# A change to a kernel

A Trainium2 kernel in raw Bass. Each change is traced through the code before it is run; then its result is given, and at the end why.

## The inputs

From the reference program:

~~~python
D_MODEL = 1024
BATCH = 1
SEQ = 1024
DEPTH = 1
DEC_BATCH = 8
DEC_SEQ = 4
PAST_LEN = 2048
PAGE_SIZE = 128
NORM_EPS = 1e-6
SSD_D_INNER = D_MODEL
SSD_HEAD_DIM = 64
SSD_N_HEADS = SSD_D_INNER // SSD_HEAD_DIM
SSD_N_GROUPS = 4
SSD_D_STATE = 128
SSD_CONV = 4
SSD_CHUNK = 128
SSD_CONV_DIM = SSD_D_INNER + 2 * SSD_N_GROUPS * SSD_D_STATE
ATT_WINDOWS = (128, 512, 2048)
ATT_DILATIONS = (1, 4, 16)
ATT_N_GROUPS = 3
ATT_HEADS = 8
ATT_HEAD_DIM = 64
ATT_WIDTH = ATT_HEADS * ATT_HEAD_DIM
ROPE_DIM = ATT_HEAD_DIM // 4
ROPE_THETA = 500000.0
MEM_LEN = 256
MEM_HEADS = 4
MEM_HEAD_DIM = 128
MEM_WIDTH = MEM_HEADS * MEM_HEAD_DIM
N_BRANCHES = 3
IN_SIZES = (SSD_D_INNER, SSD_CONV_DIM, SSD_N_HEADS, ATT_N_GROUPS * 3 * ATT_WIDTH, ATT_WIDTH, MEM_WIDTH, MEM_WIDTH, N_BRANCHES * D_MODEL)
D_IN_PROJ = sum(IN_SIZES)
NEG_INF = -1e30
kernel_name = 'hybrid_ssd_dilated_attn_decoder_step'
~~~

The reference program's inputs, by name, type and shape:

~~~text
x_prompt: float32 [1, 1024, 1024]
x_sample: float32 [8, 4, 1024]
mem_prompt: float32 [1, 256, 1024]
cache_win128_kv: float32 [8, 128, 2, 8, 64]
cache_win512_kv: float32 [8, 512, 2, 8, 64]
cache_win2048_kv: float32 [8, 2048, 2, 8, 64]
cache_mem_kv: float32 [8, 256, 2, 4, 128]
state_conv: float32 [8, 3, 2048]
state_ssm: float32 [8, 16, 64, 128]
norm_in_w: float32 [1024]
w_in: float32 [1024, 12304]
conv_w: float32 [4, 2048]
conv_b: float32 [2048]
dt_bias: float32 [16]
a_log: float32 [16]
d_skip: float32 [16]
ssd_norm_w: float32 [1024]
mem_norm_w: float32 [1024]
w_mem_kv: float32 [1024, 1024]
w_br_ssd: float32 [1024, 1024]
w_br_att: float32 [512, 1024]
w_br_mem: float32 [512, 1024]
w_out: float32 [1024, 1024]
norm_f_w: float32 [1024]
~~~

## The kernel

This version passes the check below. Parts that the changes do not touch are left out, as marked.

~~~python
from contextlib import ExitStack
import numpy as np
import concourse.bass as bass
from concourse import mybir
F32 = mybir.dt.float32
F32R = mybir.dt.float32r
ALU = mybir.AluOpType
ACT = mybir.ActivationFunctionType
AX = mybir.AxisListType.X
P = 128
D = 1024
KT8 = D // P
SEQ = 1024
NB = SEQ // P
BS, TS = 8, 4
NS = BS * TS
TOK = SEQ + NS
MEM = 256
HEADS, HD = 8, 64
AW = HEADS * HD
MH, MD = 4, 128
GROUPS = ((128, 1), (512, 4), (2048, 16))
NG = len(GROUPS)
# ... lines 24 to 33 left out
CW = 256
THIRD = TOK // 3
# ... lines 36 to 38 left out
NFT = 48
FT_XBC, FT_GATE, FT_QMEM, FT_ZMEM = 0, 16, 40, 44
def constants():
    i = np.arange(P)
    ident = (i[:, None] == i[None, :]).astype(np.float32)
# ... lines 44 to 66 left out
    new = []
# ... lines 68 to 80 left out
    at, offset = {}, 0
    for name, a in parts.items():
        at[name] = (offset, offset + a.shape[1])
        offset += a.shape[1]
    return np.ascontiguousarray(np.concatenate(list(parts.values()), 1), dtype=np.float32), at
CONST, CONST_AT = constants()
# ... lines 87 to 91 left out
PASSES = ((1, 4),)
# ... lines 93 to 95 left out
def plan():
# ... lines 97 to 121 left out
    units = []
# ... lines 123 to 184 left out
    for g in range(NG):
        for h in range(2):
            qkv = [chunk(k, (g, h), "w_in", C_QKV + g * 3 * AW + j * AW + CW * h) for j, k in enumerate("qkv")]
# ... lines 188 to 203 left out
    def gate_steps(k):
        steps = []
        for n in take(k):
            steps += [[s] for s in project(n) + [("split", n)]]
        return steps
    steps = gate_steps(N_SAMPLE_FILL)
    side = [[]] * 7
# ... lines 211 to 218 stand in the diff
        weight += 1
        if weight >= 4:
            side.append(group)
            group, weight = [], 0
    side += [group + [("skey", len(sets))], [("ssoft", 0)], [], [], [("ssoft", 1)], [], [], [("ssoft", 2)], [], []]
    sval = []
    for n in range(len(values)):
# ... lines 226 to 228 left out
    side += [sum(sval[i:i + 8], []) for i in range(0, len(sval), 8)]
    sched += spread(side, steps)
    steps = gate_steps(1)
    for i, x in enumerate([[("sod", 15)], [("soT", 5)], [("sout", 2)], [], [("ssd_setup",)], [("tail",)], [("ssd_dA",)]]):
        sched += x + steps[i]
    core = []
# ... lines 235 to 273 left out
    for s in [s for s in sched if s[0] == "split" and ("low", s[1]) not in sched]:
        i = sched.index(s)
        later = [k for k in range(i + 1, min(i + 16, len(sched))) if sched[k][0] == "pv" or sched[k][0] == "ssd" and sched[k][2] == 3]
        at = (later[0] if later else i) + 1
        sched.insert(at + (sched[at][0] == "turn" if at < len(sched) else 0), ("low", s[1]))
    return chunks, sched, units, sets, values, part_end
def build_program(nc, io, outs):
    chunks, sched, units, sets, values, part_end = plan()
# ... lines 282 to 333 left out
    o_use, o_count = {}, 0
# ... lines 335 to 355 left out
    with ExitStack() as ctx:
        def sem(name):
            return ctx.enter_context(nc.semaphore(name))
        def sb(stack, name, shape, dt=F32):
            return stack.enter_context(nc.sbuf_tensor(name, shape, dt))
        def dram(name, shape):
            return nc.dram_tensor(name, shape, F32, kind="Internal").ap()
        featT = dram("feat_T", [NFT, P, TOK])
        zrow = dram("z_rows", [TOK, D])
        zarow = dram("z_att_rows", [TOK, AW])
        qkv_s = dram("qkv_sample", [2, NS, NG * 3 * AW])
# ... lines 367 to 370 left out
        bank = [ctx.enter_context(nc.psum_tensor(f"bank{i}", [P, 512], F32)) for i in range(8)]
        con = sb(ctx, "con", [P, NCONST])
        def table(name):
            a, b = CONST_AT[name]
            return con[:, a:b]
# ... lines 376 to 423 left out
        area = ExitStack()
# ... lines 425 to 430 left out
        Vm = sb(area, "Vm", [P, 2, MH * MD])
        area.close()
        area = ExitStack()
        qmem = sb(area, "qmem", [P, MH, TOK])
        zmem = sb(area, "zmem", [P, MH, TOK])
        sb(area, "below_fraw_b", [P, 11 * D - 2 * MH * TOK])
        fraw_b = sb(area, "fraw_b", [P, 3 + SEQ + BS * (TS + 3)])
        area.close()
        area = ExitStack()
        QT = sb(area, "QT", [P, 4, SEQ])
        KTt = sb(area, "KT", [P, 4, SEQ])
        V = sb(area, "V", [P, NB, AW])
        area.close()
        area = ExitStack()
        mo = sb(area, "mo", [P, 2, NG, OROW])
        mz = sb(area, "mz", [P, 2, AW])
        macc = sb(area, "macc", [P, 2, AW])
        mtmp = sb(area, "mtmp", [P, AW])
        mst = sb(area, "mst", [P, 2, AW])
        mw = sb(area, "mw", [P, 128])
        area.close()
        NRING = 6
        area = ExitStack()
        sumrow = sb(area, "sumrow", [P, NG * 256 + 2 * NG * (P + NS)])
# ... lines 455 to 473 stand in the diff
        sb(area, "above_v_low", [P, NG * 256 + 2 * NG * (P + NS) + 2 * P - 3 * AW])
        v_high = sb(area, "v_high", [P, 4, AW], F32R)
        sb(area, "above_v_high", [P, 128 + 4 * AW + NS + 8 * NS + AW])
        vS_r = sb(area, "vS_r", [NG * NS, 3, AW], F32R)
        area.close()
        area = ExitStack()
# ... lines 480 to 492 left out
        area = ExitStack()
# ... lines 494 to 499 left out
        area = ExitStack()
# ... lines 501 to 514 left out
        sTn = obuf[0:NS, :, :].rearrange("p a c -> p (a c)")[:, 0:NG * 256].rearrange("p (g n) -> p g n", g=NG)
# ... lines 516 to 549 left out
        s_ptA = sem("s_ptA")
        s_ptD = sem("s_ptD")
        s_pv = sem("s_pv")
        s_o = sem("s_o")
# ... lines 554 to 583 left out
        def perm_out(i, dst):
            old, new = PASSES[i]
# ... lines 586 to 588 left out
        def perm_in(i, src):
            old, new = PASSES[i]
# ... lines 591 to 593 left out
        def third_parts(u, j):
            lo, hi = THIRD * j, THIRD * j + THIRD
# ... lines 596 to 609 left out
        def qz_stored(eng):
            for j in range(2):
                eng.wait_ge(s_fst[j], 16 * n_qz // 2)
# ... lines 613 to 696 left out
        s_mgd = sem("s_mgd")
        s_mge = sem("s_mge")
        s_mgl = [sem(f"s_mgl{i}") for i in range(2)]
        s_mgm = sem("s_mgm")
        s_mgs = [sem(f"s_mgs{i}") for i in range(2)]
        s_mgt = sem("s_mgt")
# ... lines 703 to 712 left out
        s_add = sem("s_add")
# ... lines 714 to 719 left out
        s_qsh = sem("s_qsh")
        s_qsl = sem("s_qsl")
# ... lines 722 to 731 left out
        s_snc = sem("s_snc")
        s_snp = sem("s_snp")
        s_so = sem("s_so")
        s_sost = sem("s_sost")
        s_sp = sem("s_sp")
        s_spz = sem("s_spz")
        s_sqc = sem("s_sqc")
        s_sqt = sem("s_sqt")
# ... lines 740 to 848 left out
        def merge_free(eng):
            eng.wait_ge(s_pv, len(units))
        def late_free(eng):
            eng.wait_ge(s_sost, 32 * (NG + 1))
# ... lines 853 to 859 left out
        def _(sp):
# ... lines 861 to 863 left out
            def load_gate(ft, br):
                sp.dma_start(gate1[:, br, :], featT[FT_GATE + 8 * (br + 1) + ft]).then_inc(s_g1[br], 16)
            for s in sched:
# ... lines 867 to 880 left out
                elif s[0] in ("load0", "split"):
# ... lines 882 to 886 left out
                    for i, src in enumerate(wsrc(n)):
                        sp.dma_start(w_raw[:, 4 * i:4 * i + 4, :], src).then_inc(s_w, 16)
                elif s[0] == "merge":
                    b = s[1]
                    if b == 0:
                        wait_row_stores(sp, s)
                        sp.wait_ge(s_pv, len(units))
                    if b >= 2:
                        sp.wait_ge(s_mgd, b - 1)
# ... lines 896 to 928 stand in the diff
                            sp.wait_ge(s_km, key_prod[old][0] + 1)
                        elif old < len(sets):
                            sp.wait_ge(s_skt, turn_no[old] + 1)
                        else:
                            sp.wait_ge(s_vl, old - len(sets) + 2)
                    if kind == "mem":
                        src = io["cache_mem_kv"][b, P * g:P * g + P, kv].rearrange("n h d -> n (h d)")
# ... lines 936 to 940 left out
                    sp.dma_start(kvring[:, q % NRING, :], src).then_inc(s_kv[q % NRING], 16)
# ... lines 942 to 971 left out
                elif s[0] == "p2" and s[3] == 0:
# ... lines 973 to 979 left out
                    sp.dma_start(gate2[:, :], featT[FT_GATE + ft]).then_inc(s_g2, 16)
                    sp.dma_start(acc2[:, :], accT[ft]).then_inc(s_g2, 16)
                elif s == ("ssd", 0, 0) or s[0] == "ssd" and s[2] == 3 and s[1] < NB:
# ... lines 983 to 987 left out
                    if c < NB:
                        sp.dma_start(xc[:, :, :], featT[0:16, :, P * c:P * c + P].rearrange("f p n -> p f n")).then_inc(s_xc, 16)
                    else:
                        sp.dma_start(xcs, featT[0:16, :, SEQ:].rearrange("f p n -> p f n")).then_inc(s_xc, 16)
# ... lines 992 to 1009 left out
                elif s[0] == "out":
# ... lines 1011 to 1017 left out
                    c0 = CW * chunks[n][1]
# ... lines 1019 to 1022 left out
        def _(pool):
# ... lines 1024 to 1031 left out
            for s in sched:
                if s[0] == "tok":
# ... lines 1034 to 1045 left out
                    else:
# ... lines 1047 to 1055 left out
                        if kind == "mk":
                            pool.dma_start(outs[5].rearrange("a t s h d -> (a t) s (h d)")[P * t:P * t + P, 0, CW * detail:CW * detail + CW], row).then_inc(st, 16)
# ... lines 1058 to 1062 left out
                        elif t == NB:
                            g, half = detail
                            j = "qkv".index(kind)
                            c0 = (g * 3 + j) * AW + CW * half
                            pool.dma_start(qkv_s.rearrange("a n c -> (a n) c")[:, c0:c0 + CW], row[0:2 * NS, :]).then_inc(st, 16)
# ... lines 1068 to 1071 left out
                elif s[0] == "feat" and s[3] == 2:
# ... lines 1073 to 1075 left out
                    if is_conv[(s[1], s[2])]:
                        c = conv_no[(s[1], s[2])]
                        fraw = fraw_of(c)
                        pool.dma_start(tailT[ft, :, 0:3], fraw[:, SEQ:SEQ + 3]).then_inc(s_tail[c % 2], 16)
                        pool.dma_start(tailT[ft, :, 3:35].rearrange("p (b t) -> p b t", t=TS),
                                       fraw[:, 3 + SEQ:].rearrange("p (b t) -> p b t", t=TS + 3)[:, :, 3:]).then_inc(s_tail[c % 2], 16)
                    elif ft >= FT_QMEM:
                        pool.dma_start(featT[ft, :, SEQ:], kept(ft)[:, SEQ:]).then_inc(s_fst[k % 2], 16)
                    else:
                        pool.dma_start(featT[ft], fstage[:, k % 2, :]).then_inc(s_fst[k % 2], 16)
                elif s[0] == "silu":
                    k = feat_no[(s[1], s[2])]
                    pool.wait_ge(s_silu, conv_no[(s[1], s[2])] + 1)
                    pool.dma_start(featT[chunks[s[1]][1] + s[2]], fstage[:, k % 2, :]).then_inc(s_fst[k % 2], 16)
                elif s[0] == "pv":
                    a = s[1]
                    u = units[a]
                    o = o_use[a]
                    if u[0] == "mem":
                        pool.wait_ge(s_o, o + 1)
                        pool.dma_start(yT[12:16, :, P * u[1]:P * u[1] + P].rearrange("h p n -> p h n"),
                                       obuf[:, o % 2, 0:512].rearrange("p (h n) -> p h n", h=MH)).then_inc(s_ost[o % 2], 16)
                    else:
                        pool.wait_ge(s_o, o + 1)
# ... lines 1100 to 1105 left out
                        else:
                            dsts = [(0, P, cols.rearrange("(i r) c -> r i c", r=8)[b])]
                        for p0, np_, dst in dsts:
                            pool.dma_start(dst, obuf[p0:p0 + np_, o % 2, 0:HROW]).then_inc(s_ost[o % 2], 16)
                elif s[0] == "mturn":
                    b = s[1]
                    pool.wait_ge(s_mge, b + 1)
# ... lines 1113 to 1123 stand in the diff
                    for i in range(2):
                        pool.dma_start(yT[8 + 4 * i:12 + 4 * i, :, SEQ:].rearrange("h p n -> p h n"), ysam[:, i, :, :]).then_inc(s_sost, 16)
                elif s[0] == "p1" and s[3] == 1 and s[4] == 2:
                    ft = chunks[s[1]][1] + s[2]
                    pool.wait_ge(s_p1, ft + 1)
                    pool.dma_start(accT[ft], acc_of(ft)[:, :]).then_inc(s_p1st[ft % 2], 16)
                elif s[0] == "ssd" and s[2] == 0:
# ... lines 1131 to 1138 left out
                    nc.gpsimd.tensor_tensor(skip[0:m, :].rearrange("p (h d) -> p h d", h=SH), xtok[0:m, :].rearrange("p (h d) -> p h d", h=SH),
                                            hrow[0:m, 2, :].unsqueeze(2).broadcast_to([m, SH, SP]), ALU.mult).then_inc(s_pool, 1)
# ... lines 1141 to 1164 left out
                elif s[0] == "tail":
                    pool.wait_ge(s_tle, 4)
                    pool.dma_start(outs[6][0], Lflat[0:3, :]).then_inc(s_tls, 16)
                    for b in range(BS):
                        pool.dma_start(outs[11][b], Lflat[4 + 4 * b:7 + 4 * b, :]).then_inc(s_tls, 16)
                elif s[0] == "out" and chunks[s[1]][1] == 3:
                    t = s[2]
                    pool.wait_ge(s_xn, n_norm + NB + 1 + t + 1)
                    if t < NB:
                        pool.dma_start(outs[0][0, P * t:P * t + P], orows[:, t, :]).then_inc(s_y, 16)
                    else:
                        pool.dma_start(outs[1].rearrange("b t d -> (b t) d"), orows[0:NS, t, :]).then_inc(s_y, 16)
# ... lines 1177 to 1184 left out
        def _(act):
            nchain = [0]
            def link(ins):
                nchain[0] += 1
                ins.then_inc(s_act, 1)
                act.wait_ge(s_act, nchain[0])
            def split_hi(n):
# ... lines 1192 to 1194 left out
                act.activation(w_hi[:, n % 2, :, :], w_raw[:, :, :], ACT.Copy).then_inc(s_whi, 1)
            def value_hi(n):
# ... lines 1197 to 1200 left out
                act.activation(v_hi(n), kvring[:, q % NRING, :], ACT.Copy).then_inc(s_vh, 1)
            for s in sched:
# ... lines 1203 to 1214 left out
                elif s[0] == "norm_h":
# ... lines 1216 to 1218 left out
                    for q in range(2):
                        src = bank[3 + 2 * (i % 2) + q][:, :].rearrange("p (k n) -> p k n", k=4)[:, :, 0:m]
                        act.activation(norm_dst(i, True, q), src, ACT.Copy).then_inc(s_hhi, 1)
# ... lines 1222 to 1225 left out
                elif s[0] == "dt_w":
                    act.wait_ge(s_par, 32)
                    act.activation(wdt[:, :, 0, :], wdt_raw[:, :, :], ACT.Copy).then_inc(s_dte, 1)
# ... lines 1229 to 1238 left out
                elif s[0] == "mem_out" or s[0] == "tok" and chunks[s[1]][0] not in ("mk", "mv"):
# ... lines 1240 to 1248 left out
                    elif kind == "v" and t < NB:
                        g, half = detail
                        dst = V[:, t, CW * half:CW * half + CW]
                        if t == 0:
                            if (g, half) == (0, 0):
                                act.wait_ge(s_o, n_mem)
# ... lines 1255 to 1267 left out
                elif s[0] == "feat":
# ... lines 1269 to 1287 left out
                    if conv:
                        fraw = fraw_of(conv_no[(n, f)])
                        if j < 2:
                            act.activation(fraw[:, 3 + THIRD * j:3 + THIRD * j + THIRD], psum, ACT.Copy).then_inc(s_pjev, 1)
                        else:
                            k0 = SEQ - 2 * THIRD
                            act.activation(fraw[:, 3 + 2 * THIRD:3 + SEQ], psum[:, 0:k0], ACT.Copy)
                            act.activation(fraw[:, 3 + SEQ:].rearrange("p (b t) -> p b t", t=TS + 3)[:, :, 3:],
                                           psum[:, k0:].rearrange("p (b t) -> p b t", t=TS), ACT.Copy).then_inc(s_pjev, 1)
# ... lines 1297 to 1302 left out
                elif s[0] == "perm":
# ... lines 1304 to 1309 left out
                    for j, (dst, src) in enumerate(perm_pairs(hTw, 0, 6, fwide[:, 0, :])):
# ... lines 1311 to 1313 left out
                        act.activation(dst[:, SEQ:], src[:, SEQ:], ACT.Copy).then_inc(s_prmh, 1)
# ... lines 1315 to 1333 left out
                elif s[0] == "ptrans":
# ... lines 1335 to 1339 left out
                    act.activation(softT[:, a % 2, 0:2, 0:kb, :],
                                   bank[5][:, 0:2 * kb * P].rearrange("p (h k n) -> p h k n", h=2, k=kb), ACT.Copy).then_inc(s_ptA, 1)
                elif s[0] == "merge":
                    b = s[1]
                    act.wait_ge(s_mgm, b + 1)
                    act.activation(mw[:, 32:56], mw[:, 0:24], ACT.Exp, scale=HD ** -0.5).then_inc(s_mgx, 1)
                elif s[0] == "mturn":
                    b = s[1]
                    act.wait_ge(s_mgt, b + 1)
                    if b >= 2:
# ... lines 1350 to 1365 stand in the diff
                    if v >= 2:
                        act.wait_ge(s_sks, v - 1)
                    act.activation(kset[:, v % 2, :, :], bank[5 + v % 2][:, :].rearrange("p (i n) -> p i n", i=4), ACT.Copy).then_inc(s_skA, 1)
                elif s == ("ssoft", 0):
                    act.wait_ge(s_sks, n_turns)
                    act.activation(sT[:, 0, :], bank[7][:, 256:512], ACT.Copy)
                    act.activation(mS, bank[7][:, 0:256], ACT.Copy).then_inc(s_sa, 1)
                    act.activation(vS_r[:, 1, :], vS[:, 0, :], ACT.Copy).then_inc(s_vh, 1)
# ... lines 1374 to 1382 left out
                elif s == ("ssoft", 2):
                    for half in range(2):
# ... lines 1385 to 1388 left out
                        hb = slice(4 * half, 4 * half + 4)
# ... lines 1390 to 1396 left out
                    act.activation(mP[:, :, :, 0:16], bank[7][:, 256:512].rearrange("p (k b r) -> p k b r", k=2, b=BS), ACT.Copy).then_inc(s_sc5, 1)
# ... lines 1398 to 1415 left out
                elif s[0] == "ya":
# ... lines 1417 to 1420 left out
                    act.activation(yAh[:, k, :], ya_slot(k), ACT.Copy).then_inc(s_yah, 1)
                elif s[0] == "yb":
                    k = s[1]
                    at = k % 3
                    act.wait_ge(s_kv[at], kv_loads(at) + 16 * len(range(at, KT8, 3)) + 16 * (k // 3 + 1))
                    if k == 6:
                        act.wait_ge(s_p1st[0], 16 * KT8 // 2)
                    act.activation(yBh[:, k, :], yb_slot(k), ACT.Copy).then_inc(s_yah, 1)
                elif s[0] == "ssd":
                    _, c, q = s
                    m = P if c < NB else NS
                    if q == 0:
# ... lines 1433 to 1439 left out
                        act.activation(xtok[0:m, 512:D], bank[4][0:m, :], ACT.Copy).then_inc(s_dxt, 1)
                        act.wait_ge(s_db, c + 1)
                        act.activation(btok[0:m, :], bank[5][0:m, :], ACT.Copy).then_inc(s_dbt, 1)
# ... lines 1443 to 1514 left out
        def _(dve):
            nchain = [0]
            def link(ins):
                nchain[0] += 1
                ins.then_inc(s_dve, 1)
                dve.wait_ge(s_dve, nchain[0])
# ... lines 1521 to 1530 left out
            def sum_heads(x):
                g, tok = where[x]
# ... lines 1533 to 1537 left out
            for s in sched:
# ... lines 1539 to 1577 left out
                elif s[0] == "tok" and chunks[s[1]][0] in ("q", "k"):
# ... lines 1579 to 1583 left out
                    at = 3 * NB if t == NB else g * NB + t
# ... lines 1585 to 1628 left out
                elif s[0] == "feat" and s[3] == 2 and is_conv[(s[1], s[2])]:
# ... lines 1630 to 1639 left out
                    for tap in range(CONV):
# ... lines 1641 to 1649 left out
                        else:
                            dve.scalar_tensor_tensor(y, x, wcol, y, ALU.mult, ALU.add)
                            dve.scalar_tensor_tensor(ys, xs, wcol, ys, ALU.mult, ALU.add).then_inc(s_conv, 1)
                elif s[0] == "scores":
# ... lines 1654 to 1660 left out
                    for j in range(2):
# ... lines 1662 to 1665 left out
                        else:
                            c0 = CONST_AT[mask][0]
                            ins = dve.tensor_tensor(dst, src, con[:, c0:c0 + w].unsqueeze(1).broadcast_to([P, 2, w]), ALU.add)
                        ins.then_inc(s_msk if j else s_msk3, 1)
                elif s[0] == "softmax":
# ... lines 1671 to 1688 left out
                    if u[0] == "mem":
                        dve.wait_ge(s_exp, a + 1)
                        link(dve.reciprocal(mstat[:, slot, 8:12], mstat[:, slot, 0:4]))
                        dve.tensor_tensor(soft[:, slot, :, :], soft[:, slot, :, :],
                                          mstat[:, slot, 8:12].unsqueeze(2).broadcast_to([P, 4, CW]), ALU.mult).then_inc(s_pn, 1)
                elif s[0] == "ptrans":
# ... lines 1695 to 1699 left out
                    dve.tensor_copy(softT[:, a % 2, 2:4, 0:kb, :],
                                    bank[6][:, 0:2 * kb * P].rearrange("p (h k n) -> p h k n", h=2, k=kb)).then_inc(s_ptD, 1)
                elif s[0] == "pv":
# ... lines 1703 to 1705 left out
                    if u[0] == "mem":
# ... lines 1707 to 1710 left out
                        dve.tensor_tensor(obuf[:, o % 2, 0:512].rearrange("p (h n) -> p h n", h=MH),
                                          bank[7][:, :].rearrange("p (h n) -> p h n", h=MH),
                                          zmem[:, :, P * t:P * t + P], ALU.mult).then_inc(s_o, 1)
                    else:
                        dve.wait_ge(s_pv, a + 1)
                        dve.wait_ge(s_exp, a + 1)
                        dve.tensor_copy(obuf[:, o % 2, 0:CW], bank[7][:, 0:CW]).then_inc(s_o, 1)
                elif s[0] == "merge":
# ... lines 1719 to 1727 left out
                    e = mw[:, 32:56].rearrange("p (g h) -> p g h", g=NG)
                    le = mw[:, 64:88].rearrange("p (g h) -> p g h", g=NG)
# ... lines 1730 to 1732 left out
                    dve.tensor_tensor(gfh(mw[:, 0:24]), top, fh(mm).unsqueeze(1).broadcast_to([P, NG, 2, HH]), ALU.subtract).then_inc(s_mgm, 1)
                    dve.wait_ge(s_mgx, b + 1)
                    link(dve.tensor_tensor(gfh(mw[:, 64:88]), tot, gfh(mw[:, 32:56]), ALU.mult))
                    link(dve.tensor_tensor(r, le[:, 0, :], le[:, 1, :], ALU.add))
                    link(dve.tensor_tensor(r, r, le[:, 2, :], ALU.add))
                    link(dve.reciprocal(r, r))
                    link(dve.tensor_tensor(le, e, r.unsqueeze(1).broadcast_to([P, NG, HEADS]), ALU.mult))
                    if b >= 2:
                        dve.wait_ge(s_mgt, b - 1)
                    acc = macc[:, sl, :].rearrange("p (f h d) -> p f h d", f=2, h=HH)
                    tmp = mtmp[:, :].rearrange("p (f h d) -> p f h d", f=2, h=HH)
                    for g in range(NG):
                        o = halves[:, g, :, 0:CW].rearrange("p f (h d) -> p f h d", h=HH)
                        w = fh(le[:, g, :]).unsqueeze(3).broadcast_to([P, 2, HH, HD])
                        if g == 0:
                            link(dve.tensor_tensor(acc, o, w, ALU.mult))
                        else:
                            link(dve.tensor_tensor(tmp, o, w, ALU.mult))
# ... lines 1751 to 1775 stand in the diff
                    dve.wait_ge(s_kv[n % NRING], 16 * (n // NRING + 1))
                    dve.wait_ge(s_qb, x + 1)
                    if x >= 2:
                        dve.wait_ge(s_kr, x - 1)
                    dve.tensor_tensor(prod[:, x % 2, :], kvring[:, n % NRING, :], bank[3 + x % 4][:, :], ALU.mult).then_inc(s_km, 1)
                    if x >= 1:
                        sum_heads(x - 1)
                    if x == n_prods - 1:
                        sum_heads(x)
                        dve.tensor_copy(pm_late[:, :], zero_col.broadcast_to([P, 4 * AW]))
# ... lines 1786 to 1791 left out
                elif s == ("ssoft", 0):
                    a, b_ = CONST_AT["old"]
                    n0 = CONST_AT["new"][0]
                    dve.wait_ge(s_sks, n_turns)
                    dve.wait_ge(s_kr, n_prods)
                    dve.tensor_copy(turned_r[:, :], zero_col.broadcast_to([P, 4 * AW])).then_inc(s_kr, 1)
                    for half in range(2):
# ... lines 1799 to 1803 left out
                        new = bank[3 + half][:, 384:480].rearrange("p (g n) -> p g n", g=NG)
# ... lines 1805 to 1825 left out
                elif s == ("ssoft", 2):
                    dve.wait_ge(s_vh, 1)
                    dve.tensor_tensor(vS_r[:, 2, :], vS[:, 0, :], vS_r[:, 1, :].bitcast(F32), ALU.subtract).then_inc(s_vl, 1)
# ... lines 1829 to 1841 left out
                    dve.tensor_tensor(mP[:, :, :, 16:32], bank[7][:, 256:512].rearrange("p (k b r) -> p k b r", k=2, b=BS),
                                      mP[:, :, :, 0:16].bitcast(F32), ALU.subtract).then_inc(s_sc6, 1)
# ... lines 1844 to 1847 left out
                elif s[0] == "sod":
                    x = s[1]
                    y = turned_with(x)
                    nh, name, n, at = (HEADS, "head_att", 64, x % 2) if x < BS else (MH, "head_mem", 32, x % 4)
# ... lines 1852 to 1857 left out
                    dve.tensor_tensor(odiag[y % 2][n * at:n * at + n, :].rearrange("p (h d) -> p h d", h=nh),
                                      part_bank(x)[0:n, :].rearrange("p (h d) -> p h d", h=nh),
                                      table(name)[0:n, :].unsqueeze(2).broadcast_to([n, nh, AW // nh]), ALU.mult).then_inc(s_od, 1)
                elif s == ("sout", 2):
                    dve.wait_ge(s_oT, 6)
                    dve.wait_ge(s_spz, 16 * 9)
# ... lines 1864 to 1872 left out
                elif s[0] == "ssd_setup":
# ... lines 1874 to 1882 left out
                    dve.tensor_scalar(sc[:, 7, :], sc[:, 9, :], 1.0, None, ALU.add).then_inc(s_s0, 1)
# ... lines 1884 to 2053 left out
                elif s[0] == "out":
# ... lines 2055 to 2059 left out
                    c0 = CW * chunks[n][1]
# ... lines 2061 to 2070 left out
        def _(pe):
            ident = table("ident")
# ... lines 2073 to 2112 left out
            for s in sched:
# ... lines 2114 to 2144 left out
                elif s[0] in ("tok", "feat"):
# ... lines 2146 to 2157 left out
                    hi, lo = (lambda k: place_hi(u, k)), (lambda k: place_lo(u, k))
# ... lines 2159 to 2188 left out
                elif s[0] == "turn":
# ... lines 2190 to 2193 left out
                    if kind == "mk":
                        pe.wait_ge(s_pjev, proj[("tok", n, 1)] + 1)
                    else:
                        pe.wait_ge(s_rope, roped[("tok", n, t)] + 1)
# ... lines 2198 to 2201 left out
                    for i in range(4 if kind == "mk" else 2):
                        at = (c + i // 2) % 4
                        ins = pe.transpose(bank[7 if kind == "mk" else 3][:, P * i:P * i + P], rows[:, at, P * (i % 2):P * (i % 2) + P], ident)
                    ins.then_inc(s_turn, 1)
                elif s[0] == "scores":
# ... lines 2207 to 2211 left out
                    if u[0] == "mem":
                        t = u[1]
                        if a == 0:
                            pe.wait_ge(s_pjev, max(v for x, v in proj.items() if x[0] == "feat" and chunks[x[1]][1] >= FT_QMEM) + 1)
# ... lines 2216 to 2229 left out
                elif s[0] == "ptrans":
# ... lines 2231 to 2236 left out
                    if a >= 1:
                        pe.wait_ge(s_ptA, a)
                        pe.wait_ge(s_ptD, a)
                    for h in range(4):
                        for k in range(kb):
                            c0 = ((h % 2) * kb + k) * P
                            ins = pe.transpose(bank[5 + h // 2][:, c0:c0 + P], soft[:, a % 2, h, P * k:P * k + P], ident)
                    ins.then_inc(s_pt, 1)
                elif s[0] == "pv":
# ... lines 2246 to 2249 left out
                    pe.wait_ge(s_ptA, a + 1)
                    pe.wait_ge(s_ptD, a + 1)
                    if o >= 1:
                        pe.wait_ge(s_o, o)
# ... lines 2254 to 2260 left out
                    else:
# ... lines 2262 to 2264 left out
                        for h in range(4):
                            c0 = (4 * half + h) * HD
                            for k in range(kb):
                                ins = pe.matmul(bank[7][:, HD * h:HD * h + HD], softT[:, a % 2, h, k, :],
                                                V[:, b0 + k, c0:c0 + HD], start=(k == 0), stop=(k == kb - 1))
                    ins.then_inc(s_pv, 1)
                elif s[0] == "mturn":
                    b = s[1]
                    if b == 0:
                        pe.wait_ge(s_msk, len(units))
                    if b >= 2:
                        pe.wait_ge(s_mge, b - 1)
                    pe.wait_ge(s_mgd, b + 1)
                    for i in range(4):
# ... lines 2279 to 2313 stand in the diff
                    v = turn_no.get(n, n_turns)
                    if n < len(sets):
# ... lines 2316 to 2322 stand in the diff
                        for i in range(4):
                            ins = pe.transpose(bank[5 + v % 2][:, P * i:P * i + P], kvring[:, n % NRING, P * i:P * i + P], ident)
                        ins.then_inc(s_skt, 1)
                    if v >= 1:
                        w = v - 1
                        kind, b, g, t = sets[turn_set[w]]
                        keys_evicted(pe, w)
                        for i in range(4):
                            if kind == "att":
                                out = bank[7][:, 256:512].rearrange("p (n h) -> p n h", h=HEADS)[:, TS * b:TS * b + TS, 2 * i:2 * i + 2]
                                ins = pe.matmul(out, kset[:, w % 2, i, :], qbd[:, 0, i, TS * b:TS * b + TS, :], start=True, stop=True)
                            else:
                                out = bank[7][:, P * g:P * g + P].rearrange("p (b t h) -> p b t h", t=TS, h=MH)[:, b, :, i]
                                ins = pe.matmul(out, kset[:, w % 2, i, :], mq[:, i, TS * b:TS * b + TS], start=True, stop=True)
                        ins.then_inc(s_sks, 1)
                elif s == ("ssoft", 0):
                    pe.wait_ge(s_sa, 1)
                    pe.wait_ge(s_kr, n_prods)
                    for half in range(2):
                        for g in range(NG):
                            pe.transpose(bank[3 + half][:, P * g:P * g + P], sT[:, g, P * half:P * half + P], ident)
                            ins = pe.transpose(bank[3 + half][:, 384 + NS * g:384 + NS * g + NS], sTn[:, g, P * half:P * half + P], ident[0:NS, 0:NS])
# ... lines 2345 to 2348 left out
                elif s == ("ssoft", 2):
                    for half in range(2):
# ... lines 2351 to 2353 left out
                        pe.transpose(bank[3 + half][0:NG * NS, 0:P], srow[:, half, NG * P:], ident).then_inc(s_sb, 1)
# ... lines 2355 to 2383 left out
                elif s[0] == "soT":
                    x = s[1]
                    pe.wait_ge(s_od, last_part(x) + 1)
                    tok = table("tok_att" if x < BS // 2 else "tok_mem")
                    w = NS // 4 if x < BS // 2 else NS // 2
                    c0 = 32 * x if x < BS // 2 else 128 + 64 * (x - BS // 2)
# ... lines 2390 to 2408 left out
                elif s[0] in ("p1", "p2", "out"):
# ... lines 2410 to 2426 left out
                    if s[0] == "out":
                        t = s[2]
                        m = P if t < NB else NS
                        c0 = P * t
# ... lines 2431 to 2554 left out
OUTS = [(1, SEQ, D), (BS, TS, D), (1, 128, 2, HEADS, HD), (1, 512, 2, HEADS, HD), (1, SEQ, 2, HEADS, HD),
        (1, MEM, 2, MH, MD), (1, CONV - 1, CD), (1, SH, SP, SN), (BS, TS, 2, HEADS, HD), (BS, TS, 2, HEADS, HD),
        (BS, TS, 2, HEADS, HD), (BS, CONV - 1, CD), (BS, SH, SP, SN)]
def kernel(**inputs):
# ... lines 2559 to 2565 left out
    outs = [nc.dram_tensor(f"out_{i}", shape, F32, kind="ExternalOutput").ap() for i, shape in enumerate(OUTS)]
# ... lines 2567 to 2569 left out
~~~

## The check

Each version is built for the chip and then run in the instruction-level simulator with its race detector on. The run must end, and the outputs must be finite and agree with the reference within bounds. A version can fail by a data race, a semaphore race, a deadlock, NaN or inf, wrong values, a read of memory that it has not written, or a refusal by the build. The simulator fills memory that was never written with NaN and refuses most reads of bytes that still belong to an earlier tile.

## Change 1, to the kernel above

~~~diff
--- before.py
+++ after.py
@@ -211,8 +211,7 @@
     for b in range(NB):
         side += [[("merge", b)], [], [("mturn", b - 1)] if b else [], []]
     side += [[("mturn", NB - 1)]]
-    for g in range(NG):
-        side += [[("sprep", g)], []]
+    side += [[("sprep", 0)], [], [("sscore", 0)], []]
     group, weight = [], 0
     for n, x in enumerate(sets):
         group.append(("skey", n))
@@ -455,19 +454,20 @@
         sb(area, "pad_s", [P, 2 * P])
         qbd = sb(area, "qbd", [P, NG, 4, NS, 2])
         kTs = sb(area, "kTs", [P, NG, 4, NS])
-        qS = sb(area, "q_s", [2 * NS, NG - 1, AW], F32R)
+        qS = sb(area, "q_s", [P, AW], F32R)
+        sb(area, "pad_q", [P, AW - NS])
         pm_late = sb(area, "pm_late", [P, 4 * AW], F32R)
-        unit_r = sb(area, "unit_r", [2 * NS, NS], F32R)
+        unit_r = sb(area, "unit_r", [P, 2 * NS], F32R)
         ysam = sb(area, "ysam", [P, 2, 4, NS])
         zas = sb(area, "zas", [NS, AW])
         vS = sb(area, "vS", [NG * NS, 3, AW])
-        qkS = sb(area, "qkS", [NS, 2, AW])
+        qkS = sb(area, "qkS", [NG * NS, 2, AW])
         kvring = sb(area, "kvring", [P, NRING, AW])
         mq = sb(area, "mq", [P, MH, NS])
         mzs = sb(area, "mzs", [P, MH, NS])
         sT = sumrow[:, 0:NG * 256].rearrange("p (g n) -> p g n", g=NG)
         srow = sumrow[:, NG * 256:].rearrange("p (h n) -> p h n", h=2)
-        slow = sumrow[0:NS, 0:2 * AW].rearrange("p (j c) -> p j c", j=2)
+        slow = kvring[0:NG * NS, 4:6, :]
         area.close()
         area = ExitStack()
         v_low = sb(area, "v_low", [P, 3, AW], F32R)
@@ -896,33 +896,30 @@
                     for g in range(NG):
                         sp.dma_start(mo[:, b % 2, g, :], orow[g][P * b:P * b + P]).then_inc(s_mgl[b % 2], 16)
                     sp.dma_start(mz[:, b % 2, :], zarow[P * b:P * b + P]).then_inc(s_mgl[b % 2], 16)
+                    if b == 1:
+                        for g in range(NG):
+                            src = qkv_s[:, :, 3 * AW * g:3 * AW * g + 3 * AW].rearrange("a n (j c) -> a n j c", j=3)
+                            own = slice(NS * g, NS * g + NS)
+                            sp.dma_start(qkS[own, :, :], src[0, :, 0:2, :]).then_inc(s_sp, 16)
+                            sp.dma_start(slow[own, :, :], src[1, :, 0:2, :]).then_inc(s_sp, 16)
+                            for part in range(2):
+                                sp.dma_start(vS[own, 2 * part, :], src[part, :, 2, :]).then_inc(s_sp, 16)
                 elif s[0] == "sprep":
-                    g = s[1]
-                    src = qkv_s[:, :, 3 * AW * g:3 * AW * g + 3 * AW].rearrange("a n (j c) -> a n j c", j=3)
-                    if g:
-                        sp.wait_ge(s_sqt, g)
-                        if g == 2:
-                            sp.wait_ge(s_qsl, 1)
-                        sp.wait_ge(s_sost, 32 * g)
-                    sp.dma_start(qkS[:, :, :], src[0, :, 0:2, :]).then_inc(s_sp, 16)
-                    for part in range(2):
-                        sp.dma_start(vS[NS * g:NS * g + NS, 2 * part, :], src[part, :, 2, :]).then_inc(s_sp, 16)
-                    if g == 0:
-                        sp.wait_ge(s_mgt, NB)
-                        sp.wait_ge(s_mgd, NB)
-                        for i in range(2):
-                            sp.wait_ge(s_mgs[i], 16 * 4)
-                    sp.dma_start(slow, src[1, :, 0:2, :]).then_inc(s_sp, 16)
-                    if g == 0:
-                        qz_stored(sp)
-                        for h in range(MH):
-                            sp.dma_start(mq[:, h, :], featT[FT_QMEM + h, :, SEQ:]).then_inc(s_spz, 16)
-                            sp.dma_start(mzs[:, h, :], featT[FT_ZMEM + h, :, SEQ:]).then_inc(s_spz, 16)
-                        sp.dma_start(zas[0:NS, :], zarow[SEQ:]).then_inc(s_spz, 16)
+                    sp.wait_ge(s_mgd, NB)
+                    qz_stored(sp)
+                    for h in range(MH):
+                        sp.dma_start(mq[:, h, :], featT[FT_QMEM + h, :, SEQ:]).then_inc(s_spz, 16)
+                        sp.dma_start(mzs[:, h, :], featT[FT_ZMEM + h, :, SEQ:]).then_inc(s_spz, 16)
+                    sp.wait_ge(s_mge, NB)
+                    for i in range(2):
+                        sp.wait_ge(s_mgs[i], 16 * 4)
+                    sp.dma_start(zas[0:NS, :], zarow[SEQ:]).then_inc(s_spz, 16)
                 elif s[0] in ("skey", "sval") and s[1] < len(sets):
                     q = s[1] + (len(sets) if s[0] == "sval" else 0)
                     kv = int(s[0] == "sval")
                     kind, b, g, t = (values if kv else sets)[s[1]]
+                    if q in (4, 5):
+                        sp.wait_ge(s_add, 1)
                     if q >= NRING:
                         old = q - NRING
                         if old in key_prod:
@@ -1113,11 +1110,11 @@
                     pool.dma_start(yT[8:12, :, P * b:P * b + P].rearrange("i p n -> p i n"),
                                    mst[:, b % 2, :].rearrange("p (i n) -> p i n", i=4)).then_inc(s_mgs[b % 2], 16)
                 elif s[0] == "sprep":
-                    g = s[1]
-                    pool.wait_ge(s_add, g + 1)
-                    out = outs[8 + g].rearrange("b t s h d -> (b t) s (h d)")
-                    pool.dma_start(out[:, 0, :], qkS[:, 1, :]).then_inc(s_sost, 16)
-                    pool.dma_start(out[:, 1, :], vS[NS * g:NS * g + NS, 0, :]).then_inc(s_sost, 16)
+                    pool.wait_ge(s_add, 2)
+                    for g in range(NG):
+                        out = outs[8 + g].rearrange("b t s h d -> (b t) s (h d)")
+                        pool.dma_start(out[:, 0, :], qkS[NS * g:NS * g + NS, 1, :]).then_inc(s_sost, 16)
+                        pool.dma_start(out[:, 1, :], vS[NS * g:NS * g + NS, 0, :]).then_inc(s_sost, 16)
                 elif s == ("sout", 2):
                     wait_part1_stores(pool)
                     pool.wait_ge(s_so, 1)
@@ -1350,16 +1347,17 @@
                         act.wait_ge(s_mgs[b % 2], 16 * (b // 2))
                     act.activation(mst[:, b % 2, :], bank[3 + b % 2][:, :], ACT.Copy).then_inc(s_mge, 1)
                 elif s[0] == "sprep":
-                    g = s[1]
-                    act.wait_ge(s_add, g + 1)
-                    if g == 0:
-                        for j in range(2):
-                            r = slice(NS * j, NS * j + NS)
-                            act.activation(unit_r[r, :], table("ident")[r, r], ACT.Copy)
-                    else:
-                        act.activation(qS[0:NS, g - 1, :], qkS[:, 0, :], ACT.Copy).then_inc(s_qsh, 1)
-                    act.wait_ge(s_snp, g + 1)
-                    act.activation(sTn[:, g, :], bank[7][0:NS, 0:256], ACT.Copy).then_inc(s_snc, 1)
+                    act.wait_ge(s_add, 1)
+                    for k, c0 in enumerate((0, NS, NS, 2 * NS)):
+                        r = slice(NS * k, NS * k + NS)
+                        act.activation(unit_r[r, :], table("ident")[r, c0:c0 + 2 * NS], ACT.Copy)
+                    for g in (1, 2):
+                        hi = slice(NS * g, NS * g + NS)
+                        act.activation(qS[hi, :], qkS[hi, 0, :], ACT.Copy).then_inc(s_qsh, 1)
+                elif s[0] == "sscore":
+                    act.wait_ge(s_snp, 1)
+                    act.activation(sTn[:, 0:2, :], bank[7][0:NS, :].rearrange("p (g n) -> p g n", g=2), ACT.Copy)
+                    act.activation(sTn[:, 2, :], bank[3][0:NS, 0:256], ACT.Copy).then_inc(s_snc, 1)
                 elif s[0] == "skey" and s[1] in turn_no and on_act[turn_no[s[1]]]:
                     v = turn_no[s[1]]
                     act.wait_ge(s_skt, v + 1)
@@ -1751,25 +1749,21 @@
                             link(dve.tensor_tensor(acc, acc, tmp, ALU.add))
                     dve.tensor_tensor(macc[:, sl, :], macc[:, sl, :], mz[:, sl, :], ALU.mult).then_inc(s_mgd, 1)
                 elif s[0] == "sprep":
-                    g = s[1]
-                    if g == 0:
-                        dve.wait_ge(s_mgt, NB)
-                        for i in range(2):
-                            dve.wait_ge(s_mgs[i], 16 * 4)
-                        dve.wait_ge(s_mgd, NB)
-                        link(dve.memset(qbd[:, :, :, :, :], 0.0))
-                    dve.wait_ge(s_sp, 64 * (g + 1))
-                    dve.tensor_tensor(qkS[:, :, :], qkS[:, :, :], slow[:, 0:2, :], ALU.add)
-                    new = vS[NS * g:NS * g + NS, :, :]
-                    dve.tensor_tensor(new[:, 0, :], new[:, 0, :], new[:, 2, :], ALU.add).then_inc(s_add, 1)
-                    dve.wait_ge(s_sqt, g + 1)
-                    q = bank[5][:, 0:128].rearrange("p (i n) -> p i n", i=4)
-                    if g:
-                        dve.wait_ge(s_qsh, g)
-                        dve.tensor_tensor(qS[NS:2 * NS, g - 1, :], qkS[:, 0, :], qS[0:NS, g - 1, :].bitcast(F32), ALU.subtract).then_inc(s_qsl, 1)
-                    dve.tensor_copy(qbd[0:64, g, :, :, 0], q[0:64])
-                    dve.tensor_copy(qbd[64:128, g, :, :, 1], q[64:128])
-                    dve.tensor_copy(kTs[:, g, :, :], bank[5][:, 128:256].rearrange("p (i n) -> p i n", i=4)).then_inc(s_sqc, 1)
+                    dve.wait_ge(s_mgd, NB)
+                    dve.wait_ge(s_sp, 16 * 12)
+                    dve.tensor_tensor(qkS[:, :, :], qkS[:, :, :], slow, ALU.add).then_inc(s_add, 1)
+                    dve.tensor_tensor(vS[:, 0, :], vS[:, 0, :], vS[:, 2, :], ALU.add).then_inc(s_add, 1)
+                    link(dve.memset(qbd[:, :, :, :, :], 0.0))
+                    dve.wait_ge(s_sqt, 1)
+                    q = bank[5][:, 0:384].rearrange("p (i g n) -> p g i n", i=4, g=NG)
+                    dve.tensor_copy(qbd[0:64, :, :, :, 0], q[0:64])
+                    dve.tensor_copy(qbd[64:128, :, :, :, 1], q[64:128])
+                    dve.tensor_copy(kTs[:, :, :, :], bank[6][:, 0:384].rearrange("p (i g n) -> p g i n", i=4, g=NG)).then_inc(s_sqc, 1)
+                    dve.wait_ge(s_qsh, 2)
+                    for g, at in ((1, 0), (2, 3)):
+                        hi = slice(NS * g, NS * g + NS)
+                        ins = dve.tensor_tensor(qS[NS * at:NS * at + NS, :], qkS[hi, 0, :], qS[hi, :].bitcast(F32), ALU.subtract)
+                    ins.then_inc(s_qsl, 1)
                 elif s[0] == "skey" and s[1] in key_prod:
                     n = s[1]
                     x = key_prod[n][0]
@@ -2279,35 +2273,32 @@
                         ins = pe.transpose(bank[3 + b % 2][:, P * i:P * i + P], macc[:, b % 2, P * i:P * i + P], ident)
                     ins.then_inc(s_mgt, 1)
                 elif s[0] == "sprep":
-                    g = s[1]
-                    pe.wait_ge(s_add, g + 1)
-                    if g == 0:
-                        pe.wait_ge(s_ptA, len(units))
-                        pe.wait_ge(s_ptD, len(units))
-                        pe.wait_ge(s_o, o_count)
-                        pe.wait_ge(s_mge, NB)
-                    else:
-                        pe.wait_ge(s_sqc, g)
+                    pe.wait_ge(s_add, 1)
+                    pe.wait_ge(s_ptA, len(units))
+                    pe.wait_ge(s_ptD, len(units))
                     for j in range(2):
                         for i in range(4):
-                            c0 = P * j + NS * i
-                            ins = pe.transpose(bank[5][:, c0:c0 + NS], qkS[:, j, P * i:P * i + P], ident[0:NS, 0:NS])
+                            ins = pe.transpose(bank[5 + j][:, 96 * i:96 * i + 96], qkS[:, j, P * i:P * i + P], ident[0:96, 0:96])
                     ins.then_inc(s_sqt, 1)
-                    pe.wait_ge(s_sqc, g + 1)
-                    if g:
-                        pe.wait_ge(s_snc, g)
-                    for i in range(4):
-                        ins = pe.matmul(bank[7][0:NS, 0:256].rearrange("p (n h) -> p n h", h=8)[:, :, 2 * i:2 * i + 2],
-                                        kTs[:, g, i, :], qbd[:, g, i, :, :], start=True, stop=True)
+                elif s[0] == "sscore":
+                    pe.wait_ge(s_sqc, 1)
+                    pe.wait_ge(s_o, o_count)
+                    pe.wait_ge(s_mge, NB)
+                    for g in range(NG):
+                        out = bank[7][0:NS, 256 * g:256 * g + 256] if g < 2 else bank[3][0:NS, 0:256]
+                        for i in range(4):
+                            ins = pe.matmul(out.rearrange("p (n h) -> p n h", h=8)[:, :, 2 * i:2 * i + 2],
+                                            kTs[:, g, i, :], qbd[:, g, i, :, :], start=True, stop=True)
                     ins.then_inc(s_snp, 1)
                 elif s[0] == "skey" and s[1] in key_prod:
                     x, g, tok = key_prod[s[1]]
-                    pe.wait_ge(s_qsl, g)
+                    pe.wait_ge(s_qsl, 1)
+                    pe.wait_ge(s_snc, 1)
                     if x >= 4:
                         pe.wait_ge(s_km, x - 3)
                     elif x >= 2:
-                        pe.wait_ge(s_sqc, NG)
-                    pe.matmul(bank[3 + x % 4][:, :], unit_r[:, tok:tok + 1].broadcast_to([2 * NS, P]), qS[:, g - 1, :],
+                        pe.wait_ge(s_sqc, 1)
+                    pe.matmul(bank[3 + x % 4][:, :], unit_r[:, NS * (g - 1) + tok:NS * (g - 1) + tok + 1].broadcast_to([P, P]), qS[:, :],
                               start=True, stop=True).then_inc(s_qb, 1)
                 elif s[0] == "skey":
                     n = s[1]
@@ -2316,7 +2307,7 @@
                         pe.wait_ge(s_kv[n % NRING], 16 * (n // NRING + 1))
                         if v == 0:
                             pe.wait_ge(s_km, n_prods)
-                            pe.wait_ge(s_snc, NG)
+                            pe.wait_ge(s_snc, 1)
                             pe.wait_ge(s_spz, 16 * 9)
                         if v >= 2:
                             keys_evicted(pe, v - 2)
~~~

### Trace

1. The hunks in order.
- plan: three `sprep` steps become one `("sprep", 0)` and a new `("sscore", 0)`.
- SBUF: `qS` becomes [128, 512], `pad_q` [128, 480] is new, `unit_r` [128, 64], `qkS` [96, 2, 512], `slow` moves from `sumrow` to `kvring[0:96, 4:6, :]`.
- SP: 12 loads of `qkS`, `slow`, `vS` move into `merge` b == 1 on `s_sp`; `sprep` keeps `mq`, `mzs`, `zas` on `s_spz`; ring slots 4, 5 wait `s_add >= 1`.
- Pool: six stores on `s_sost` after `s_add >= 2`.
- ACT: `unit_r` in four blocks, `qS` high parts (`s_qsh`), `sscore` copies banks 7 and 3 to `sTn`.
- DVE: two adds on `s_add`, the `qbd` memset, copies from banks 5 and 6, two subtracts into `qS` (`s_qsl`).
- PE: eight transposes into banks 5, 6; `sscore` matmuls into banks 7, 3; the `skey` product contracts 128 partitions; `s_snc` target 1.

2. Layout, in floats per partition. `qS` + `pad_q` + `unit_r`: before 1024 + 32 = 1056, now 512 + 480 + 64 = 1056; `qkS` stays 1024 wide. Offsets: `sumrow` 0..1728, `pad_s` ..1984, `qbd` ..2752, `kTs` ..3136, `qS` ..3648, `pad_q` ..4128, `pm_late` ..6176, `unit_r` ..6240, `ysam` ..6496, `zas` ..7008, `vS` ..8544, `qkS` ..9568, `kvring` ..12640, `mq` ..12768, `mzs` ..12896. `vS_r` starts at 1536 + 448 + 2048 + 2976 = 7008, on `vS` + 0 would need 7008: they agree. Merge area, with `OROW` left out (W = 6·OROW): `mo` 0..W, `mz`, `macc` 1024 each, `mtmp` 512, `mst` 1024, `mw` 128, ending at W + 3712. The attention area `QT`/`KT`/`V` spans 0..12288.

3. Do the early loads land on live data? `vS`, `qkS`, `slow` (slots 4, 5: 11616..12640) overlay `KT` and `V`. SP waits `sp.wait_ge(s_pv, len(units))` at b == 0, before b == 1 on the same queue, so PE's reads of them are finished. Against the merge area: `vS` starts at 7008, so the loads are clear if W + 3712 ≤ 7008, OROW ≤ 549. A row holds two halves of 256 plus statistics, but the definition of `OROW` is left out, so the bound is not formed exactly. The waits fit it: `zas` (6496..7008) is loaded only after `s_mge`, `s_mgs`, which suits `mst` reaching into it. `qkv_s` in DRAM is covered by `wait_row_stores(sp, s)` at b == 0, whose body is left out.

4. Counts. `s_sp`: 3 × 4 DMAs = 192 = `16 * 12`, one wait for the total. `s_add` reaches 1 on the `qkS` add, 2 on the `vS` add. `s_sost`: 6 × 16 = 96 plus 32 at `sout` = 128 = `32 * (NG + 1)`. `s_qsh` 2, `s_qsl`, `s_sqt`, `s_sqc`, `s_snp`, `s_snc` 1 each; each changed wait asks that value. The chain SP → DVE add → PE transposes → DVE copies → PE scores → ACT copy has no cycle.

5. Removed DVE waits `s_mgt`, `s_mgs` before the `qbd` memset (1984..2752) and `kTs` (..3136). With W near 3100 to 3290 these lie mostly in `mo`, last read by DVE merges, closed by `dve.wait_ge(s_mgd, NB)`. `qS` (3136..3648) lies in `mo`/`mz`; ACT writes it after `s_add >= 1`, which follows that DVE wait. `unit_r` (6176..6240) is the open question: with W ≈ 3168, `mst` spans about 5728..6752 and contains it. ACT writes `unit_r` after `act.wait_ge(s_add, 1)`. Before the change `s_add` followed `dve.wait_ge(s_mgs[i], 16 * 4)`, so the pool stores from `mst` were done. Now neither DVE nor ACT waits for them at `sprep`; ACT's last `s_mgs` wait is `16 * (b // 2)` = 48 at b = 6 and 7, covering stores up to b = 4 and 5. Slot 0 of `mst` (about 5728..6240) is written at b = 6 and read by the pool DMA that brings `s_mgs[0]` to 64. ACT's `unit_r` write is unordered against that read. For any W from 2657 to 3296, `mst` = W + 2560..W + 3584 overlaps 6176..6240 (W + 2560 < 6240 and W + 3584 > 6176). With `0:CW` halves of 256 a row is at least 512, so W ≥ 3072: the overlap holds whenever OROW ≤ 613, and a larger value breaks step 3 instead. A data race at run time.

6. New operands against the build. The loop `for g, at in ((1, 0), (2, 3))` gives `dve.tensor_tensor(qS[0:32], qkS[32:64, 0, :], qS[32:64])` and `qS[96:128]` from partitions 64:96. Both inputs start in the same partition each time; only the output differs, in 32-partition blocks. The Trainium skill, VectorE: DVE Perf Modes, refuses differing input starts, which does not occur here. `qkS` + `slow` both start at partition 0 over 96 partitions. ACT copies use one `r` on both sides, with starts 0, 32, 64, 96. `ident[r, c0:c0 + 64]` with c0 = 0, 32, 32, 64: column tok holds ones at rows tok and 32 + tok, column 32 + tok at rows 64 + tok and 96 + tok, matching low/high of g = 1 and high/low of g = 2. All 128 rows of `qS` and `unit_r` are written. Transposes give [128, 96] at 96·i, 384 ≤ 512 columns; the views have four dims with the partition, and the `qbd` outputs step 2.

7. PSUM. Banks 5, 6 are free after `s_ptA`, `s_ptD`; DVE reads both after `s_sqt`. Bank 3 in `sscore` waits `s_mge >= NB`, bank 7 waits `s_o`. All matmuls are single with `start=True`, so the cleared bits leave data intact. The `skey` product into `bank[3 + x % 4]` waits `s_snc >= 1`, which fires on the bank 3 copy, and banks 5, 6 follow `s_sqc`.

8. Same-engine neighbours. The memset is linked before the `qbd` copies. The subtracts read `qkS` written by the first add; `s_qsh >= 2` comes from ACT, which waited `s_add >= 1`, so that is ordered. Ring slots 4, 5 are refilled only after `s_add >= 1`, the completion of the one reader of `slow`.

9. Weighing. A correction to step 2: `vS_r` at 7008 coincides with the start of `vS` only if both areas begin alike, which the unchanged sizes preserve. No build refusal, count error or deadlock was found. The fault met first is step 5: ACT's write of `unit_r` over `mst` bytes that the pool store of block 6 reads, since the `s_mgs` waits that stood before `s_add` were removed and survive only on SP before `zas`. It depends on `OROW`, but every plausible value gives an overlap. The forecast is a data race reported by the detector.

Verdict before the run: it fails with a data race (chance of passing: 17 in 100).

### Result

The version failed with a data race.

~~~text
RaceCondition: Single-core race (core 0)
WRITE(unit_r) without proper synchronization with prior op READ(mst) that updates s_mgs0 to 64, but this WRITE only waited on s_mgs0 >= 48. The prior op is SDMA packets on SWDGE queue 0 (qPoolDynamic) engines 0,1,2,3,4,5,6,7,8,9,10,11,12,13,14,15 (#251 on engine 0).
Prior Instruction I-1408 :  PL DMACopy wait:S[s_mge]>=7 out=[dt.float32@y_T_set+1082112:[[1056, 128], [135168, 4], [1, 128]]] in=[dt.float32@mst_set:[[1024, 128], [128, 4], [1, 128]]] queue=qPoolDynamic mode=Copy oob_is_err=True cce_op=AluOpType.bypass single_packet=False ant_dge_precooked=False  update:S[s_mgs0]+=16
Current Instruction I-3309 : ACT Activation wait:S[s_add]>=1 out=[dt.float32r@unit_r_set:[[64, 32], [1, 64]]] in=[dt.float32@con_set:[[1948, 32], [1, 64]], 0, 1, 0] func=ActivationFunctionType.Copy 
~~~

## Trying a fix

Step 5 of the trace found this fault: ACT's I-3309 writes `unit_r` knowing only `s_mgs0 >= 48`, while pool's I-1408, the `mst` store that brings `s_mgs0` to 64, may still read. ACT needs both full counts. A wait there also reaches DVE's `pm_late` write through `s_qsh`.

~~~diff
--- before.py
+++ after.py
@@ -1349,4 +1349,6 @@
                 elif s[0] == "sprep":
                     act.wait_ge(s_add, 1)
+                    for i in range(2):
+                        act.wait_ge(s_mgs[i], 16 * 4)
                     for k, c0 in enumerate((0, NS, NS, 2 * NS)):
                         r = slice(NS * k, NS * k + NS)
~~~

Each `mst` slot is stored four times, so 64 is the final count and both stores are finished before `unit_r` is written. The pool stores precede `sprep` and need only earlier ACT copies, so no cycle arises. DVE's `pm_late` write follows through `s_qsh`, and its `macc` readers through `s_snc` and `s_qb`. Left-out overlays or waits on the changed counts could still hide a second fault; that risk is moderate. Chance of passing: 82 in 100.

The patched version passed the check.

The run confirms that the order missing before `unit_r` was the fault; it was not run on a chip. The two waits cure it and keep the change. They give up overlap: the `qS` copies now also wait for the last `mst` stores. "ACT needs both full counts" is unproven, since the message names slot 0 alone. DVE's `pm_late` write was already ordered: it waits on `s_kv`, whose loads SP issues after its own `s_mgs` waits.

## Why change 1 failed

The rule comes from the Trainium skill, DMA: Bandwidth & Descriptors: only the full completion increment shows that a DMA is finished.

Before the change `s_add` carried that order to ACT. DVE ran `dve.wait_ge(s_mgs[i], 16 * 4)` before the add, and SP waited the same before loading `slow`. The change drops the first and moves the load to b == 1. A chip is exposed too: a late store would send identity values into `yT` (not run).

The trace in hindsight. Step 5 decided it and holds.

Steps 3 and 5 rested on the left-out `OROW`, with W ≈ 3168 a guess, and step 3 also on the left-out body of `wait_row_stores`. The message settles that slot 0 overlaps, so W exceeds 3104. The patched version keeps the early loads unchanged, so the doubt of step 3 raised no report in the simulator. The trace named no second fault, and the run showed none.

To carry over. When a change removes semaphore waits from one engine or moves loads earlier, list every write on other engines that was ordered only through that engine's later increment. Where such a write lands in an overlaid SBUF area, compare the count it still waits for with the full count of the DMAs that read the old tensor.
